# A change to a kernel

A Trainium2 kernel in raw Bass. Each change is traced through the code before it is run; then its result is given, and at the end why.

## The inputs

From the reference program:

~~~python
D_MODEL = 1024
BATCH = 1
SEQ = 256
DEPTH = 4
DEC_BATCH = 1
DEC_SEQ = 64
PAST_LEN = 128
CHUNK = 64
N_MIXERS = 3
N_A = (DEPTH + 2) // 3
N_B = (DEPTH + 1) // 3
N_C = DEPTH // 3
NORM_EPS = 1e-6
ROPE_THETA = 500000.0
Q_BLOCK = 128
A_HEADS = 16
A_HEAD_DIM = 64
A_KV_HEADS = 2
A_ROT = A_HEAD_DIM // 4
IDX_HEADS = 8
IDX_DIM = 64
IDX_ROT = IDX_DIM // 4
TOPK_MAX = 256
A_O_Q = A_HEADS * A_HEAD_DIM
A_O_K = A_O_Q + A_KV_HEADS * A_HEAD_DIM
A_O_V = A_O_K + A_KV_HEADS * A_HEAD_DIM
A_O_QI = A_O_V + IDX_HEADS * IDX_DIM
A_O_KI = A_O_QI + IDX_DIM
A_IN = A_O_KI + IDX_HEADS
B_HEAD_DIM = 64
B_HEADS = D_MODEL // B_HEAD_DIM
B_DECAY_LORA = 64
B_ICL_LORA = 64
B_GATE_LORA = 128
B_GN_EPS = 64e-5
C_HEADS = 16
C_NOPE = 64
C_ROPE = 32
C_V = 64
C_Q_RANK = 512
C_KV_RANK = 256
C_IN = C_Q_RANK + C_KV_RANK + C_ROPE
D_FF = 2816
CONV_W = 3
kernel_name = 'hybrid_dsa_rwkv7_mla_convffn_step'
F32 = jnp.float32
~~~

The reference program's inputs, by name, type and shape:

~~~text
x_prompt: float32 [1, 256, 1024]
x_sample: float32 [1, 64, 1024]
cache_a_k: float32 [2, 1, 128, 2, 64]
cache_a_v: float32 [2, 1, 128, 2, 64]
cache_a_idx: float32 [2, 1, 128, 64]
state_b_wkv: float32 [1, 1, 16, 64, 64]
state_b_shift: float32 [1, 1, 1024]
cache_c_latent: float32 [1, 1, 128, 256]
cache_c_rope: float32 [1, 1, 128, 32]
state_ffn_conv: float32 [4, 1, 2, 5632]
n_mix: float32 [4, 1024]
n_ffn: float32 [4, 1024]
n_final: float32 [1024]
a_w_in: float32 [2, 1024, 1864]
a_w_out: float32 [2, 1024, 1024]
b_mu: float32 [1, 6, 1024]
b_w_rkv: float32 [1, 3, 1024, 1024]
b_w0: float32 [1, 1024]
b_w1: float32 [1, 1024, 64]
b_w2: float32 [1, 64, 1024]
b_a0: float32 [1, 1024]
b_a1: float32 [1, 1024, 64]
b_a2: float32 [1, 64, 1024]
b_g1: float32 [1, 1024, 128]
b_g2: float32 [1, 128, 1024]
b_k_k: float32 [1, 1024]
b_k_a: float32 [1, 1024]
b_r_k: float32 [1, 16, 64]
b_ln_w: float32 [1, 1024]
b_ln_b: float32 [1, 1024]
b_w_out: float32 [1, 1024, 1024]
c_w_in: float32 [1, 1024, 800]
c_g_q: float32 [1, 512]
c_g_kv: float32 [1, 256]
c_w_uq: float32 [1, 512, 1536]
c_w_ukv: float32 [1, 256, 2048]
c_w_out: float32 [1, 1024, 1024]
f_w_up: float32 [4, 1024, 5632]
f_w_conv: float32 [4, 3, 5632]
f_b_conv: float32 [4, 5632]
f_w_down: float32 [4, 2816, 1024]
~~~

## The kernel

This version passes the check below. Parts that the changes do not touch are left out, as marked.

~~~python
from contextlib import ExitStack
import numpy as np
import concourse.bass as bass
from concourse import mybir
F32 = mybir.dt.float32
F32R = mybir.dt.float32r
ALU = mybir.AluOpType
ACT = mybir.ActivationFunctionType
D, KD = 1024, 8
SEQ, DEC, PAST = 256, 64, 128
T = DEC + SEQ
KEYS = PAST + T
DEPTH, DFF = 4, 2816
NF = DFF // 128
TG = T + 2
# ... lines 16 to 19 left out
REPLACED, INVALID, OFF = -3.3e38, -2.0e38, -1e30
A_SCALE, I_SCALE, C_SCALE = 64 ** -0.5, 512 ** -0.5, 96 ** -0.5
DECAY = -float(np.exp(np.float32(-0.5)))
VECS = [("f_w_conv", 4 * 3 * 44), ("f_b_conv", 4 * 44), ("state_ffn_conv", 4 * 2 * 44), ("n_mix", 32), ("n_ffn", 32),
        ("n_final", 8), ("b_mu", 48), ("b_w0", 8), ("b_a0", 8), ("b_k_k", 8), ("b_k_a", 8), ("b_r_k", 8),
        ("b_ln_w", 8), ("b_ln_b", 8), ("state_b_shift", 8), ("c_g_q", 4), ("c_g_kv", 2)]
VOFF, _n = {}, 0
for _name, _rows in VECS:
    VOFF[_name] = _n
# ... lines 29 to 35 stand in the diff
COFF, _n = {}, 0
for _name, _w in CONSTS:
    COFF[_name] = (_n, _w)
    _n += _w
NCONST = _n
def constants():
    c = np.zeros((128, NCONST), np.float32)
    def put(name, a):
        o, w = COFF[name]
# ... lines 45 to 50 stand in the diff
    def tables(rot):
        half = rot // 2
        inv = np.float32(500000.0) ** (-np.arange(half, dtype=np.float32) / np.float32(half))
        ang = (pos[:, None] * inv[None, :]).astype(np.float32)
        return np.cos(ang).T, np.sin(ang).T
    def rotate(rot, base, n, m):
        p = np.zeros((n, m), np.float32)
# ... lines 58 to 63 left out
    place = np.zeros((128, 96), np.float32)
    place[96 + np.arange(32), 64 + np.arange(32)] = 1.0
    put("place", place)
    rot = rotate(32, (64,), 96, 96)
    placed = np.zeros((128, 96), np.float32)
    placed[96:128] = rot[64:96]
    put("place_rot", placed)
    cos, sin = tables(16)
    ca, sa = np.ones((128, T), np.float32), np.zeros((128, T), np.float32)
# ... lines 73 to 75 left out
    put("cos_a", ca)
    put("sin_a", sa)
    cos, sin = tables(32)
    cc, sc = np.ones((96, T), np.float32), np.zeros((96, T), np.float32)
    cc[64:80], cc[80:96], sc[64:80], sc[80:96] = cos, cos, -sin, sin
    put("cos_c", cc)
# ... lines 82 to 107 left out
        self.kind, self.idx, self.kt, self.w, self.loads, self.chunks = kind, idx, kt, w, loads, chunks
# ... lines 109 to 114 left out
def build(nc, i_, o_):
# ... lines 116 to 174 left out
    with ExitStack() as ctx:
# ... lines 176 to 187 left out
        def sem(name):
# ... lines 189 to 191 left out
        V = sb("V", [128, VGROUPS * 128])
# ... lines 193 to 200 left out
        sq = sb("sq", [128, 2, T])
# ... lines 202 to 205 left out
        xn = sb("xn", [128, 2, T])
# ... lines 207 to 217 left out
        def C(name, rows=128):
            o, w = COFF[name]
            return con[0:rows, o:o + w]
        def vcol(name, j):
            return V[:, VOFF[name] + j:VOFF[name] + j + 1]
# ... lines 223 to 231 left out
        gated = take("gated", [128, TG])
# ... lines 233 to 261 left out
        SC = take("SC", [128, 576])
        SW = take("SW", [128, 576])
# ... lines 264 to 289 left out
        HN = take("HN", [128, KD, T])
        XX = take("XX", [128, KD, T])
        AR = take("AR", [128, 2, KD, T])
        LW, R = AR[:, 0, :, :], AR[:, 1, :, :]
        MX = LW
        K = take("K", [128, KD, T])
        A = take("A", [128, KD, T])
        VV = take("VV", [128, KD, T])
        over_s = over + 7 * size([128, KD, T])
        take = region(over_s + size([128, KD, T]))
        G = take("G", [128, KD, T])
        LT = take("LT", [128, T])
        LTg = at("LTg", [128, T], F32, rms_at)
        Dend = take("Dend", [128, KD, 5])
        onemka = take("onemka", [128, KD])
        sho = take("sho", [128, 16])
        shot = take("shot", [16, 128])
        TK = at("TK", [128, 2, T], F32, rms_at)
# ... lines 308 to 323 left out
        SSi = chunk_parts("SSi", sq_at)
# ... lines 325 to 334 left out
        psum = [ctx.enter_context(nc.psum_tensor(f"bank{b}", [128, 512], F32)) for b in range(8)]
        w_raw = [sem("w_raw0"), sem("w_raw1")]
        (w_hi, w_lo, mm_done, con_in, vec_in, x_in, cache_in, stored) = map(
            sem, "w_hi w_lo mm_done con_in vec_in x_in cache_in stored".split())
        (vt_ready, v_copied, xt_ready, x_done, sq_done, ssq_done, ms_done, rms_done, xn_done) = map(
            sem, "vt_ready v_copied xt_ready x_done sq_done ssq_done ms_done rms_done xn_done".split())
        (u_evac, c2_done, hist_done, ust_done, ffn_step, silu_done, g_done, ust_turned, ust_copied) = map(
            sem, "u_evac c2_done hist_done ust_done ffn_step silu_done g_done ust_turned ust_copied".split())
        (tile_evac, perm_done, cos_done, rope_done, turned, turned_in, rows_out, dots_done, relu_done, score_done,
         mask_done, mask_copied) = map(sem, ("tile_evac perm_done cos_done rope_done turned turned_in rows_out dots_done "
                                             "relu_done score_done mask_done mask_copied").split())
        (qk_done, max_done, exp_done, prob_done, pt_turned, pt_act, pt_dve, pv_done, oh_done, ol_done) = map(
            sem, "qk_done max_done exp_done prob_done pt_turned pt_act pt_dve pv_done oh_done ol_done".split())
        rows_turned = sem("rows_turned")
        (swap_done, dve_c, act_c, pool_c, pads_set, y_turned, y_copied, xh_done, rstd_done, u_raw, cosr_done, rows_scaled) = map(
            sem, "swap_done dve_c act_c pool_c pads_set y_turned y_copied xh_done rstd_done u_raw cosr_done rows_scaled".split())
# ... lines 351 to 355 left out
        norm_base = np.cumsum([0] + [n for _, n in NORMS]).tolist()
# ... lines 357 to 367 left out
        class Chain:
            def __init__(self, eng, s):
                self.eng, self.s, self.n = eng, s, 0
            def __call__(self, ins):
                ins.then_inc(self.s, 1)
                self.n += 1
                self.eng.wait_ge(self.s, self.n)
        def gain(j, k):
            name, layer = j
            return vcol(name, layer * 8 + k if name != "n_final" else k)
        GAIN = {}
        for layer in range(DEPTH):
            GAIN[norm_of[layer, "mix"]] = ("n_mix", layer)
            GAIN[norm_of[layer, "ffn"]] = ("n_ffn", layer)
        GAIN[norm_final] = ("n_final", 0)
# ... lines 383 to 390 stand in the diff
        (placed, cqn_done, lat_parts, mla_turned, mla_cached, kc_rope, latf_done) = map(
            sem, "placed cqn_done lat_parts mla_turned mla_cached kc_rope latf_done".split())
        CHUNKS = 5
# ... lines 394 to 494 left out
        def _(pool):
            chain = Chain(pool, pool_c)
# ... lines 497 to 512 left out
            def squares(j, n_tiles=8):
                for k in range(n_tiles):
                    c = norm_base[j] + k + 1
                    pool.wait_ge(sq_done, c)
                    if k == 0:
                        if j:
                            pool.wait_ge(ms_done, j)
                        pool.tensor_copy(ssq[:, :], sq[:, (c - 1) % 2, :]).then_inc(ssq_done, 1)
                    else:
                        pool.wait_ge(ssq_done, c - 1)
                        pool.tensor_tensor(ssq[:, :], ssq[:, :], sq[:, (c - 1) % 2, :], ALU.add).then_inc(ssq_done, 1)
            squares(0)
            def split_lo(n, first, end):
                pool.wait_ge(w_hi, n + 1)
                pool.wait_ge(w_lo, n)
                w_ = slabs[n].kt * slabs[n].w // 4
                for part in range(first, end):
                    c_ = slice(w_ * part, w_ * part + w_)
                    ins = pool.tensor_tensor(lo[n % 2][:, c_], raw[n % 2][:, c_], hi[n % 2][:, c_].bitcast(F32), ALU.subtract)
                if end == 4:
                    ins.then_inc(w_lo, 1)
# ... lines 534 to 543 left out
            def ffn(layer):
# ... lines 545 to 548 left out
                for j in range(2):
                    ins = pool.memset(upad[:, j, :, 66:68], 0.0)
                ins.then_inc(pads_set, 1)
                pool.wait_ge(rstd_done, norm_of[layer, "ffn"] + 1)
                def step(f, j, first):
# ... lines 554 to 558 left out
                    for c, n_ in ((0, 64), (64, SEQ)):
                        cols_ = slice(c + 2 + 2 * (c > 0), c + 2 + 2 * (c > 0) + n_)
                        ins = pool.tensor_tensor(upad[:, j, :, cols_], upad[:, j, :, cols_],
                                                 rstd[:, c:c + n_].rearrange("p (o n) -> p o n", o=1).to_broadcast([128, 2, n_]), ALU.mult)
                    ins.then_inc(u_evac, 1)
                    pool.wait_ge(u_evac, f + (F0 + 1))
                    for seg, c in ((0, 64), (1, TG)):
                        ins = pool.tensor_copy(
                            ust[:, seg, :, :].rearrange("p r (h f) -> p h r f", h=2)[:, :, :, bass.ds(f, 1)].rearrange("p h r f -> p h (r f)"),
                            upad[:, j, :, c:c + 2])
                    ins.then_inc(ust_done, 1)
# ... lines 570 to 575 left out
            def pool_rwkv(layer):
# ... lines 577 to 582 left out
                    pool.dma_start(dst, src).then_inc(lora_in, 16)
                pool.wait_ge(shift_out, 1)
                for z, name in enumerate(("b_shift_sample", "b_shift_prompt")):
# ... lines 586 to 602 stand in the diff
                    pool.tensor_copy(KB[:, :, 0:64], K[:, :, 64 * c:64 * c + 64])
                    pool.tensor_copy(KB[:, :, 64:128], A[:, :, 64 * c:64 * c + 64]).then_inc(kb_done, 1)
                def plus_eye(dst, src):
                    return pool.tensor_tensor(dst[:, :, :], src[:, :, :], over_pairs("eye"), ALU.add)
                def state_out(name, src, s_):
                    dst = o_[name][0, 0].rearrange("(q e) i j -> e i q j", e=2)
                    for e in range(2):
                        pool.dma_start(dst[e], src[64 * e:64 * e + 64, :, :]).then_inc(s_, 16)
                pool.wait_ge(keys_done, KD)
                pool.wait_ge(mm_done, done_after[s0 + 11])
                side_by_side(0)
                taken(pool, "mT", 0)
                plus_eye(P0, MT).then_inc(p0_done, 1)
                side_by_side(1)
                for c in range(CHUNKS):
# ... lines 618 to 630 left out
            def pool_mla(layer):
                E, Rb, Q = E0[layer], R0[layer], Q0[layer]
                pool.wait_ge(x_done, 8 * xs_of[norm_of[layer, "mix"]] + 8)
                chain(pool.memset(cr[:, :], 0.0))
# ... lines 635 to 640 left out
                pool.tensor_tensor(qcos[0:96, Rb % 2, :], qraw[0:96, Rb % 2, :], C("cos_c", 96), ALU.mult).then_inc(cos_done, 1)
# ... lines 642 to 654 left out
            for layer in range(DEPTH):
                mixer, inst = layer % 3, layer // 3
                if mixer == 0:
# ... lines 658 to 666 left out
                    pool.tensor_tensor(sinr[:, :], C("sin_a"), rstd[:, :], ALU.mult).then_inc(cosr_done, 1)
# ... lines 668 to 708 left out
        def _(pe):
            ident, ones = C("ident"), C("ones")
# ... lines 711 to 731 left out
            def mean_square(j):
                pe.wait_ge(ssq_done, norm_base[j + 1])
                pe.matmul(psum[7][:, 0:T], ones, ssq[:, :], start=True, stop=True).then_inc(ms_done, 1)
# ... lines 735 to 845 left out
            def dsa(layer):
# ... lines 847 to 900 left out
                for p in range(PAIRS):
# ... lines 902 to 904 left out
                    g = slice(64 * (p // 4), 64 * (p // 4) + 64)
# ... lines 906 to 909 left out
            def pe_rwkv(layer):
                s0 = first_slab[layer, "mix"]
                pe.wait_ge(shift_set, 1)
                pe.transpose(psum[3][0:16, 0:128], sho[:, :], ident).then_inc(shift_turned, 1)
                pe.wait_ge(lora_in, 96)
                for a in range(3):
                    r_ = (slice(0, 64), slice(64, 128), slice(0, 128))[a]
                    c_ = (slice(0, 64), slice(64, 128), slice(128, 256))[a]
                    for k in range(KD):
                        pe.wait_ge(lora_mix, KD * a + k + 1)
                        last = pe.matmul(psum[4 + a][r_, 0:T], L1[:, k, c_], (LW, A, K)[a][:, k, :], start=(k == 0), stop=(k == KD - 1))
                    last.then_inc(lora_mid, 1)
                def lora_rows(m):
# ... lines 923 to 927 left out
                    for a in range(3):
                        r_ = (slice(0, 64), slice(64, 128), slice(0, 128))[a]
                        pe.matmul(psum[(2, 5)[m % 2] + a][:, 0:T], L2[r_, int(a == 2), 128 * m:128 * m + 128], (LTg if a == 2 else LT)[r_, :],
                                  start=True, stop=True).then_inc(lora_out, 1)
# ... lines 932 to 948 stand in the diff
                    if i >= 2:
                        pe.wait_ge(rkv_evac, i - 1)
# ... lines 951 to 953 left out
                    if i < 4:
                        lora_rows(2 * i)
# ... lines 956 to 961 stand in the diff
                def bank_free(name, c):
                    z = PE_AT[name, c] - 1
# ... lines 964 to 966 left out
                def col(q):
                    return slice(64 * q, 64 * q + 64)
# ... lines 969 to 975 left out
                def turn_heads(name, c, src):
                    out = bank_free(name, c)
                    for q in range(PAIRS):
                        for r_ in HALF:
                            last = pe.matmul(out[r_, col(q)], src[r_, q, :], ident[r_, r_], start=True, stop=True, skip_group_check=True)
# ... lines 981 to 983 left out
                def key_products(c):
                    heads("mT", c, of(A, c), of(MX, c))
                    heads("m", c, of(MX, c), of(A, c))
# ... lines 987 to 1064 left out
                    turn_heads("yt", c, YN)
                pe.wait_ge(state_in, 32)
                pe.wait_ge(rkv_evac, 24)
# ... lines 1068 to 1074 stand in the diff
                turns(0)
                for c in range(CHUNKS):
                    more = c + 1 < CHUNKS
# ... lines 1078 to 1130 left out
            def pe_mla(layer):
# ... lines 1132 to 1145 left out
                pe.matmul(psum[1][0:96, 0:T], C("place_rot"), kpe, start=True, stop=True).then_inc(perm_done, 1)
# ... lines 1147 to 1227 left out
        def _(act):
            chain = Chain(act, act_c)
            def split_hi(n, n_expr=None, raw_count=None):
                s_ = slabs[n]
                act.wait_ge(w_raw[n % 2], raw_after[n] if raw_count is None else raw_count)
                if n_expr is None:
                    if n >= 2:
                        act.wait_ge(mm_done, done_after[n - 2])
                else:
                    act.wait_ge(mm_done, n_expr)
                w_ = s_.kt * s_.w
                act.activation(hi[n % 2][:, 0:w_], raw[n % 2][:, 0:w_], ACT.Copy).then_inc(w_hi, 1)
# ... lines 1240 to 1242 left out
            def square(j, k, src, wait):
# ... lines 1244 to 1247 left out
                act.activation(sq[:, (c - 1) % 2, :], src, ACT.Square).then_inc(sq_done, 1)
            def root(j):
                act.wait_ge(ms_done, j + 1)
                n_ = 128.0 * NORMS[j][1]
                act.activation(rms[:, :], psum[7][:, 0:T], ACT.Sqrt, bias=eps_col, scale=1.0 / n_).then_inc(rms_done, 1)
# ... lines 1253 to 1261 left out
            def exps(q):
                act.wait_ge(max_done, q + 1)
                for u, (a, b) in enumerate(UNITS):
                    ins = act.activation(LS(q)[:, a:b], LS(q)[:, a:b], ACT.Exp, scale=-1.0,
                                         bias=negmax[:, slot(q), u:u + 1], accum_out=sums[:, slot(q), u:u + 1])
                ins.then_inc(exp_done, 1)
# ... lines 1268 to 1283 left out
            def ffn(layer):
# ... lines 1285 to 1294 left out
                def step(f, j, n_later, raw_count, mm_free, first, tile0):
# ... lines 1296 to 1299 left out
                    for h in range(2):
                        act.copy(upad[:, j, h, 2:66], ps[h][:, 0:64])
                        ins = act.copy(upad[:, j, h, 68:TG + 2], ps[h][:, 64:T])
                    ins.then_inc(u_raw, 1)
# ... lines 1304 to 1310 left out
                    for h in range(2):
                        ins = act.activation(conv[:, j, h, :], upad[:, j, h, 2:TG + 2], ACT.Identity,
                                             scale=V[:, bass.ds(f + (w_ + NF * h), 1)], bias=V[:, bass.ds(f + (b_ + NF * h), 1)])
                    ins.then_inc(c2_done, 1)
# ... lines 1315 to 1328 left out
                def down(m, k, raw2, mm2, sq_wait):
# ... lines 1330 to 1336 left out
                    act.activation(sq[:, (norm_base[jn] + k) % 2, :], xT[:, bass.ds(m, 1), :].rearrange("p o n -> p (o n)"), ACT.Square).then_inc(sq_done, 1)
# ... lines 1338 to 1407 left out
            def act_rwkv(layer):
                s0 = first_slab[layer, "mix"]
                done = done_after[s0 - 1]
                split_hi(s0 + 1)
                act.wait_ge(shift_turned, 1)
                act.copy(shot[:, :], psum[3][0:16, 0:128]).then_inc(shift_out, 1)
                def high(j, k):
                    act.wait_ge(mix_raw, KD * j + k + 1)
                    act.copy((XH, XH2, XH)[j][:, k, :], xn[:, k % 2, :]).then_inc(mix_hi, 1)
# ... lines 1417 to 1419 left out
                def middle(a):
                    r_ = (slice(0, 64), slice(64, 128), slice(0, 128))[a]
                    act.wait_ge(lora_mid, a + 1)
                    act.activation((LTg if a == 2 else LT)[r_, :], psum[4 + a][r_, 0:T], (ACT.Tanh, ACT.Copy, ACT.Sigmoid)[a]
                                   ).then_inc(lora_act, 1)
                def lora_rows(m):
                    for a in range(3):
                        act.wait_ge(lora_out, 3 * m + a + 1)
                        ps = psum[(2, 5)[m % 2] + a][:, 0:T]
                        if a < 2:
                            act.activation((LW, A)[a][:, m, :], ps, ACT.Sigmoid, bias=vcol(("b_w0", "b_a0")[a], m)).then_inc(lora_evac, 1)
                        else:
                            act.copy(G[:, m, :], ps).then_inc(lora_evac, 1)
                def tile(i):
                    act.wait_ge(mm_done, done + i + 1)
                    act.copy((K, R, VV)[i // 8][:, i % 8, :], psum[i % 2][:, 0:T]).then_inc(rkv_evac, 1)
                def key_squares(m):
                    if m >= 2:
# ... lines 1438 to 1452 stand in the diff
                highs(0, 1, 8)
                middle(2)
                for i in range(4):
                    tile(i)
                    if i % 2:
                        split_hi(s0 + i // 2 + 2)
                    lora_rows(2 * i)
# ... lines 1460 to 1478 stand in the diff
                act.wait_ge(cc_done, KD)
# ... lines 1480 to 1507 stand in the diff
                def y_squares(c):
                    taken(act, "y", c)
                    act.activation(YS[:, :, :], YC[:, :, :], ACT.Square).then_inc(y_sq, 1)
                def y_roots(c):
                    act.wait_ge(y_var, c + 1)
                    act.activation(yroot[:, :], vsum[:, :], ACT.Sqrt, bias=C("eps")[:, 1:2], scale=1.0 / 64).then_inc(y_root, 1)
# ... lines 1514 to 1516 left out
                def turned_parts(c):
                    for e in range(2):
                        evac_part(f"T{e}", c, KBt[c % 2][:, e, :, :], slice(0, 128))
                    for e in range(2):
                        evac_part(f"vt{e}", c, UV[c % 2][0:64, e, :, :], slice(0, 64))
# ... lines 1522 to 1531 stand in the diff
                    if d == 1:
                        evac("rhs", d, RH)
                    evac("m2T", c, N2)
                    if c and d != 1:
                        evac("rhs", d, RH)
                    evac("m4", c, Md)
# ... lines 1538 to 1543 stand in the diff
                    evac("qT", c, N2)
                    if c:
                        y_squares(d)
# ... lines 1547 to 1556 left out
                split_hi(first_slab[layer, "out"])
                evac("x1", c, X1)
                evac_part("u0", c, UV[c % 2][64:128, 0, :, :], slice(64, 128))
# ... lines 1560 to 1563 left out
            def act_mla(layer):
# ... lines 1565 to 1571 left out
                for t in range(7):
                    if t in (0, 2, 4):
                        split_hi(s0 + t // 2 + 1)
# ... lines 1575 to 1632 left out
        def _(dve):
            chain = Chain(dve, dve_c)
            def split_lo(n, count=None):
                s_ = slabs[n]
                dve.wait_ge(w_hi, n + 1 if count is None else count)
                w_ = s_.kt * s_.w
                dve.tensor_tensor(lo[n % 2][:, 0:w_], raw[n % 2][:, 0:w_], hi[n % 2][:, 0:w_].bitcast(F32),
                                  ALU.subtract).then_inc(w_lo, 1)
            def scale_of(j):
                dve.wait_ge(rms_done, j + 1)
                dve.reciprocal(rstd[:, :], rms[:, :]).then_inc(rstd_done, 1)
# ... lines 1644 to 1666 left out
            def maxima(q, masks, scale):
# ... lines 1668 to 1673 left out
                for u, (a, b) in enumerate(UNITS):
                    ins = dve.tensor_tensor_reduce(LS(q)[:, a:b], src[u], masks[u], -scale, 3.0e38, ALU.add, ALU.min,
                                                   negmax[:, slot(q), u:u + 1])
                ins.then_inc(max_done, 1)
            def probs(q):
                dve.wait_ge(exp_done, q + 1)
                chain(dve.reciprocal(rsum[:, slot(q), 0:5], sums[:, slot(q), 0:5]))
                for u, (a, b) in enumerate(UNITS):
                    ins = dve.tensor_scalar(LS(q)[:, a:b], LS(q)[:, a:b], rsum[:, slot(q), u:u + 1], None, ALU.mult)
                ins.then_inc(prob_done, 1)
# ... lines 1684 to 1699 left out
            def ffn(layer):
                F0 = NF * layer
                u0, d0 = first_slab[layer, "up"], first_slab[layer, "down"]
                def gate(f, j):
                    dve.wait_ge(silu_done, f + F0)
                    dve.tensor_tensor(gated[:, :], silu[:, :], conv[:, 1 - j, 1, :], ALU.mult).then_inc(ffn_step, 1)
# ... lines 1706 to 1708 left out
                    dve.tensor_copy(gh, gated[:, :]).then_inc(ffn_step, 1)
                    dve.wait_ge(ffn_step, (f + (F0 - 1)) * 6 + 6)
                    dve.tensor_tensor(gl, gated[:, :], gh.bitcast(F32), ALU.subtract).then_inc(g_done, 1)
# ... lines 1712 to 1758 left out
            def dsa(layer):
# ... lines 1760 to 1778 left out
                for h in range(8):
# ... lines 1780 to 1782 left out
                    for z, n_, a, b in parts:
                        w_ = WI[0:n_, wi_of[z], h:h + 1]
                        if h == 0:
                            ins = dve.tensor_scalar(SC[0:n_, a:b], relu[0:n_, 0, a:b], w_, None, ALU.mult)
                        else:
                            ins = dve.scalar_tensor_tensor(out=SC[0:n_, a:b], in0=relu[0:n_, h % 2, a:b], scalar=w_,
                                                           in1=SC[0:n_, a:b], op0=ALU.mult, op1=ALU.add)
                    ins.then_inc(score_done, 1)
# ... lines 1791 to 1794 left out
                for r in range(8):
                    live = parts if r < 6 else parts[:2]
                    for z, n_, a, b in live:
                        ins = dve.max(top8[0:n_, z, :], SW[0:n_, a:b])
                    chain(ins)
                    for z, n_, a, b in live:
                        ins = dve.match_replace(SW[0:n_, a:b], top8[0:n_, z, :], SW[0:n_, a:b], REPLACED)
# ... lines 1802 to 1828 left out
            def dve_rwkv(layer):
# ... lines 1830 to 1832 left out
                for k in range(KD):
                    ins = dve.scalar_tensor_tensor(out=HN[:, k, :], in0=xT[:, k, :], scalar=gain(GAIN[j], k), in1=rstd[:, :],
# ... lines 1835 to 1837 left out
                dve.tensor_copy(sho[:, 8:16], HN[:, :, T - 1]).then_inc(shift_set, 1)
                chain(dve.tensor_tensor(XX[:, :, 1:T], HN[:, :, 0:T - 1], HN[:, :, 1:T], ALU.subtract))
                dve.tensor_tensor(XX[:, :, 0], V[:, VOFF["state_b_shift"]:VOFF["state_b_shift"] + 8], HN[:, :, 0], ALU.subtract)
                chain(dve.tensor_scalar(XX[:, :, 64], HN[:, :, 64], -1.0, None, ALU.mult))
                ka = V[:, VOFF["b_k_a"]:VOFF["b_k_a"] + 8]
                dve.tensor_scalar(onemka[:, :], ka, -1.0, 1.0, ALU.mult, ALU.add)
                def mixed(dst, k, mu):
                    return dve.scalar_tensor_tensor(out=dst, in0=XX[:, k, :], scalar=vcol("b_mu", 8 * mu + k),
                                                    in1=HN[:, k, :], op0=ALU.mult, op1=ALU.add)
                for a, mu in enumerate((1, 4, 5)):
                    for k in range(KD):
                        mixed((LW, A, K)[a][:, k, :], k, mu).then_inc(lora_mix, 1)
                def mix(j, first, end):
                    lows = (XL, XL2, XL)[j]
                    def low(k):
                        dve.wait_ge(mix_hi, KD * j + k + 1)
                        dve.tensor_tensor(lows[:, k, :], xn[:, k % 2, :], (XH, XH2, XH)[j][:, k, :].bitcast(F32), ALU.subtract
                                          ).then_inc(mix_done, 1)
                    for k in range(first, end):
                        if KD * j + k >= 2:
                            dve.wait_ge(mix_done, KD * j + k - 1)
                        mixed(xn[:, k % 2, :], k, (2, 0, 3)[j]).then_inc(mix_raw, 1)
# ... lines 1860 to 1863 left out
                split_lo(s0 + 1)
                split_lo(s0 + 2)
                dve.wait_ge(lora_out, 24)
                mix(1, 0, 4)
# ... lines 1868 to 1898 stand in the diff
                        dve.wait_ge(hs_done, KD + m - 1)
                    dve.scalar_tensor_tensor(out=xn[:, m % 2, :], in0=R[:, m, :], scalar=vcol("b_r_k", m), in1=K[:, m, :],
                                             op0=ALU.mult, op1=ALU.mult).then_inc(bonus_in, 1)
# ... lines 1902 to 1927 stand in the diff
                    dve.wait_ge(rec_pe, PE_AT[name, c])
                    return bank(name, c)
                def masked(name, c, dst, mask):
# ... lines 1931 to 1940 left out
                def state_step(c):
                    b_, new = ready("z", c), Z[(c + 1) % 2]
                    end = over_rows(Dend[:, :, c])
                    if c == 1:
                        done(dve.tensor_tensor(new[:, :, :], b_, end, ALU.mult))
                    else:
                        chain(dve.tensor_tensor(new[:, :, :], b_, Z[c % 2][:, :, :], ALU.add))
                        done(dve.tensor_tensor(new[:, :, :], new[:, :, :], end, ALU.mult))
                def centre(c):
                    b_ = ready("y", c)
                    chain(dve.tensor_reduce(ysum[:, :], b_, mybir.AxisListType.X, ALU.add))
# ... lines 1952 to 1960 left out
                def gated_rows(c):
                    cols_ = slice(64 * c, 64 * c + 64)
                    ins = dve.tensor_tensor(YS[:, :, :], ready("yt", c), G[:, :, cols_], ALU.mult)
# ... lines 1964 to 1980 left out
                for c in range(CHUNKS):
# ... lines 1982 to 1998 left out
                        normalise(d)
                    if more:
                        joint(c + 1)
# ... lines 2002 to 2008 stand in the diff
                dve.wait_ge(rec_pe, PE_AT["y", c - 1])
                split_lo(first_slab[layer, "out"])
                u_part(c)
# ... lines 2012 to 2017 left out
            def dve_mla(layer):
                s0 = first_slab[layer, "mix"]
                E, Rb, Q = E0[layer], R0[layer], Q0[layer]
                split_lo(s0 + 1)
                scale_of(norm_of[layer, "mix"])
                for t in range(7):
# ... lines 2024 to 2026 left out
                    if t in (1, 3):
                        split_lo(s0 + 2 + t // 2)
                dve.wait_ge(perm_done, 1)
                dve.tensor_tensor(qsin[0:96, Rb % 2, :], psum[1][0:96, 0:T], C("sin_c", 96), ALU.mult).then_inc(swap_done, 1)
# ... lines 2031 to 2102 left out
def kernel(**inputs):
# ... lines 2104 to 2106 left out
    arrays, ins, outs = {}, {}, {}
    for name in _NAMES:
        a = np.ascontiguousarray(inputs[name])
        arrays[f"in_{name}"] = a
        ins[name] = nc.dram_tensor(f"in_{name}", a.shape, F32, kind="ExternalInput").ap()
    arrays["in_const"] = constants()
    ins["const"] = nc.dram_tensor("in_const", arrays["in_const"].shape, F32, kind="ExternalInput").ap()
    for name, shape in _OUTS:
        outs[name] = nc.dram_tensor(f"out_{name}", shape, F32, kind="ExternalOutput").ap()
# ... lines 2116 to 2118 left out
~~~

## The check

Each version is built for the chip and then run in the instruction-level simulator with its race detector on. The run must end, and the outputs must be finite and agree with the reference within bounds. A version can fail by a data race, a semaphore race, a deadlock, NaN or inf, wrong values, a read of memory that it has not written, or a refusal by the build. The simulator fills memory that was never written with NaN and refuses most reads of bytes that still belong to an earlier tile. The race detector takes semaphore waits and drains, with what follows from them, as order. Queue order serves between TensorE's matmuls and transposes, except in the row-tile case below; on another engine it does not order a compute instruction's write after an earlier compute instruction's read, whatever the distance. It also counts as data races, when nothing orders them, two engines on one PSUM bank and 32-partition quadrant, reads included; two matmuls from different row tiles of one tiling mode into one bank and quadrant; and two Pool instructions in which different Q7 cores both read or both write the same 16 partitions, the cores being counted from each operand's start partition. A wait on an engine's compute instruction covers its earlier compute instructions. Most reads of SBUF or PSUM bytes last written under another tensor's name are refused, padding included.

## Change 1, to the kernel above

~~~diff
--- before.py
+++ after.py
@@ -29,7 +29,7 @@
     _n += _rows
 NVEC = _n
 VGROUPS = -(-NVEC // 128)
-CONSTS = [("ident", 128), ("ones", 128), ("headsum", 128), ("place", 96),
+CONSTS = [("ident", 128), ("ones", 128), ("headsum", 128), ("pairsum", 32), ("pairfan", 128), ("place", 96),
           ("place_rot", 96), ("cos_a", T), ("sin_a", T), ("cos_c", T), ("sin_c", T), ("valid0", 128),
           ("valid1", 256), ("off0", 128), ("off1", 256), ("m_diag", 64), ("mt_diag", 64), ("m_off", 64),
           ("mt_strict", 64), ("mt_incl", 64), ("eye", 64), ("scan_keep", T), ("zero", 192), ("eps", 3)]
@@ -45,6 +45,12 @@
         c[:a.shape[0], o:o + w] = a
     put("ident", np.eye(128))
     put("ones", np.ones((128, 128)))
+    pick, fan = np.zeros((128, 32)), np.zeros((128, 128))
+    for e in range(2):
+        pick[64 * e:64 * e + 64, e] = 1.0
+        fan[e::32, 64 * e:64 * e + 64] = 1.0
+    put("pairsum", pick)
+    put("pairfan", fan)
     h = np.arange(128) // 64
     put("headsum", (h[:, None] == h[None, :]).astype(np.float32))
     pos = np.concatenate([PAST + np.arange(DEC), np.arange(SEQ)]).astype(np.float32)
@@ -383,8 +389,8 @@
         TILES = ((0, 64), (64, 128), (192, 128))
         (mix_done, rkv_evac, lora_in, lora_mid, lora_act, lora_out, lora_evac, shift_set, shift_turned, shift_out) = map(
             sem, "mix_done rkv_evac lora_in lora_mid lora_act lora_out lora_evac shift_set shift_turned shift_out".split())
-        (lora_mix, mix_raw, mix_hi, cc_done, decay_done, kk_sq, hs_done, hs_root, kk_used, gain_done, keys_done, bonus_in, bonus_out) = map(
-            sem, "lora_mix mix_raw mix_hi cc_done decay_done kk_sq hs_done hs_root kk_used gain_done keys_done bonus_in bonus_out".split())
+        (mx_done, lora_mix, mix_raw, mix_hi, cc_done, decay_done, kk_sq, hs_done, hs_root, hs_inv, fanned, kk_used, gain_done, keys_done, bonus_in, bonus_out) = map(
+            sem, "mx_done lora_mix mix_raw mix_hi cc_done decay_done kk_sq hs_done hs_root hs_inv fanned kk_used gain_done keys_done bonus_in bonus_out".split())
         (state_in, rec_begun, rec_pe, rec_act, rec_dve, kb_done, p0_done, iqt_done, y_sq, y_var, y_root, y_normed, y_parts) = map(
             sem, "state_in rec_begun rec_pe rec_act rec_dve kb_done p0_done iqt_done y_sq y_var y_root y_normed y_parts".split())
         state_stored, gate_done = sem("state_stored"), sem("gate_done")
@@ -586,17 +592,16 @@
                     store(o_[name][0, 0].rearrange("(k q) -> k q", q=128), shot[8 * z:8 * z + 8, :])
                 state = i_["state_b_wkv"][0, 0].rearrange("(q e) i j -> e i q j", e=2)
                 for m in range(KD):
+                    pool.wait_ge(gain_done, m + 1)
+                    pool.tensor_tensor(A[:, m, :], A[:, m, :], XX[:, m, :], ALU.mult)
                     pool.wait_ge(kk_used, m + 1)
-                    pool.tensor_tensor(A[:, m, :], A[:, m, :], XX[:, m, :], ALU.mult)
-                    pool.wait_ge(gain_done, m + 1)
-                    chain(pool.tensor_tensor(K[:, m, :], K[:, m, :], TK[:, m % 2, :], ALU.mult))
+                    chain(pool.tensor_tensor(K[:, m, :], K[:, m, :], sq[:, m % 2, :], ALU.mult))
                     pool.tensor_tensor(K[:, m, :], K[:, m, :], XX[:, m, :], ALU.mult)
                     pool.wait_ge(rkv_evac, KD + m + 1)
                     pool.tensor_tensor(R[:, m, :], R[:, m, :], HN[:, m, :], ALU.mult).then_inc(keys_done, 1)
-                    if m == 5:
-                        pool.wait_ge(hs_done, KD)
-                        for e in range(2):
-                            pool.dma_start(SSi[64 * e:64 * e + 64, :, :], state[e]).then_inc(state_in, 16)
+                pool.wait_ge(keys_done, KD)
+                for e in range(2):
+                    pool.dma_start(SSi[64 * e:64 * e + 64, :, :], state[e]).then_inc(state_in, 16)
                 def side_by_side(c):
                     if c:
                         pool.wait_ge(rec_pe, PE_AT["T1", c - 1])
@@ -932,17 +937,23 @@
                 def key_sums(m):
                     if m == 0:
                         pe.wait_ge(lora_evac, 24)
+                    pe.wait_ge(kk_sq, m + 1)
+                    j = 32 * (m % 4)
+                    pe.matmul(psum[2 + m // 4][j:j + 32, 0:T], C("pairsum"), sq[:, m % 2, :], start=True, stop=True).then_inc(hs_done, 1)
+                def key_fans(m):
+                    pe.wait_ge(hs_inv, m // 4 + 1)
                     if m >= 2:
-                        pe.wait_ge(hs_root, m - 1)
-                    pe.wait_ge(kk_sq, m + 1)
-                    pe.matmul(psum[2 + m % 2][:, 0:T], C("headsum"), sq[:, m % 2, :], start=True, stop=True).then_inc(hs_done, 1)
+                        pe.wait_ge(kk_used, m - 1)
+                    j = slice(32 * (m % 4), 32 * (m % 4) + 32)
+                    pe.matmul(psum[4 + m % 2][:, 0:T], C("pairfan")[j, :], TK[j, m // 4, :], start=True, stop=True).then_inc(fanned, 1)
                 def bonus_sums(m):
                     if m >= 2:
                         pe.wait_ge(bonus_out, m - 1)
                     pe.wait_ge(bonus_in, m + 1)
-                    pe.matmul(psum[4 + m % 2][:, 0:T], C("headsum"), xn[:, m % 2, :], start=True, stop=True).then_inc(hs_done, 1)
-                sums_at = {13: (0, 1), 14: (2, 3), 15: (4, 5), 16: (6, 7)}
-                bonus_at = {19: (0,), 20: (1,), 21: (2, 3), 22: (4, 5), 23: (6, 7)}
+                    pe.matmul(psum[6 + m % 2][:, 0:T], C("headsum"), xn[:, m % 2, :], start=True, stop=True).then_inc(hs_done, 1)
+                sums_at = {5: (0, 1), 6: (2, 3), 7: (4, 5), 8: (6, 7)}
+                fans_at = {12: (0, 1), 13: (2, 3), 14: (4, 5), 15: (6, 7)}
+                bonus_at = {18: (0,), 19: (1,), 20: (2, 3), 21: (4,), 22: (5, 6), 23: (7,)}
                 for i in range(24):
                     n, j = s0 + i // 2, i // 8
                     ready(n)
@@ -956,6 +967,8 @@
                         lora_rows(2 * i + 1)
                     for m in sums_at.get(i, ()):
                         key_sums(m)
+                    for m in fans_at.get(i, ()):
+                        key_fans(m)
                     for m in bonus_at.get(i, ()):
                         bonus_sums(m)
                 HALF = (slice(0, 64), slice(64, 128))
@@ -1068,7 +1081,8 @@
                 turn_heads("s0", 0, SSi)
                 pe.wait_ge(keys_done, KD)
                 pe.wait_ge(rkv_evac, 24)
-                pe.wait_ge(hs_root, KD)
+                pe.wait_ge(hs_root, 2)
+                pe.wait_ge(mx_done, KD)
                 key_products(0)
                 pe.wait_ge(bonus_out, KD)
                 joint(0)
@@ -1438,15 +1452,16 @@
                         act.wait_ge(hs_done, m - 1)
                     act.wait_ge(rkv_evac, m + 1)
                     act.activation(sq[:, m % 2, :], K[:, m, :], ACT.Square, scale=vcol("b_k_k", m)).then_inc(kk_sq, 1)
-                def key_roots(m):
-                    act.wait_ge(hs_done, m + 1)
-                    if m >= 2:
-                        act.wait_ge(kk_used, m - 1)
-                    act.activation(xn[:, m % 2, :], psum[2 + m % 2][:, 0:T], ACT.Sqrt).then_inc(hs_root, 1)
+                def key_roots(g):
+                    act.wait_ge(hs_done, 4 * g + 4)
+                    act.activation(TK[:, g, :], psum[2 + g][:, 0:T], ACT.Sqrt).then_inc(hs_root, 1)
                 def key_gain(m):
                     if m >= 2:
                         act.wait_ge(keys_done, m - 1)
-                    act.activation(TK[:, m % 2, :], A[:, m, :], ACT.Identity, scale=vcol("b_k_a", m), bias=onemka[:, m:m + 1]).then_inc(gain_done, 1)
+                    act.activation(sq[:, m % 2, :], A[:, m, :], ACT.Identity, scale=vcol("b_k_a", m), bias=onemka[:, m:m + 1]).then_inc(gain_done, 1)
+                def gate_scale(m):
+                    act.wait_ge(bonus_out, m + 1)
+                    act.activation(G[:, m, :], G[:, m, :], ACT.Copy, scale=vcol("b_ln_w", m)).then_inc(gate_done, 1)
                 middle(0)
                 high(0, 0)
                 middle(1)
@@ -1460,19 +1475,27 @@
                     lora_rows(2 * i + 1)
                 highs(1, 0, 4)
                 tile(4)
+                key_squares(0)
+                key_squares(1)
                 highs(1, 4, 8)
                 tile(5)
                 split_hi(s0 + 4)
+                key_squares(2)
+                key_squares(3)
                 tile(6)
+                key_squares(4)
+                key_squares(5)
+                key_roots(0)
                 tile(7)
                 highs(2, 0, 4)
                 split_hi(s0 + 5)
+                key_squares(6)
+                key_squares(7)
                 tile(8)
                 highs(2, 4, 8)
+                key_roots(1)
                 tile(9)
                 split_hi(s0 + 6)
-                key_squares(0)
-                key_squares(1)
                 tile(10)
                 tile(11)
                 split_hi(s0 + 7)
@@ -1480,28 +1503,32 @@
                 act.wait_ge(mix_done, 24)
                 chain(act.activation(XX[:, :, :], HN[:, :, :], ACT.Exp, scale=-DECAY))
                 act.activation(HN[:, :, :], HN[:, :, :], ACT.Exp, scale=DECAY).then_inc(decay_done, 1)
-                tile(12)
                 key_gain(0)
                 key_gain(1)
+                tile(12)
                 tile(13)
                 split_hi(s0 + 8)
-                for i in range(14, 18):
-                    m = 2 * (i - 14)
-                    key_roots(m)
-                    key_roots(m + 1)
-                    if m + 3 < KD:
-                        key_squares(m + 2)
-                        key_squares(m + 3)
+                key_gain(2)
+                tile(14)
+                key_gain(3)
+                tile(15)
+                split_hi(s0 + 9)
+                key_gain(4)
+                tile(16)
+                key_gain(5)
+                tile(17)
+                split_hi(s0 + 10)
+                key_gain(6)
+                tile(18)
+                key_gain(7)
+                tile(19)
+                split_hi(s0 + 11)
+                gated = 0
+                for i in range(20, 24):
                     tile(i)
-                    if i % 2:
-                        split_hi(s0 + i // 2 + 2)
-                    if m + 3 < KD:
-                        key_gain(m + 2)
-                        key_gain(m + 3)
-                for i in range(18, 24):
-                    tile(i)
-                    if i == 19:
-                        split_hi(s0 + 11)
+                    while gated < i - 18:
+                        gate_scale(gated)
+                        gated += 1
                 def evac(name, c, dst):
                     act.wait_ge(rec_pe, PE_AT[name, c])
                     act.copy(dst[:, :, :], bank(name, c)).then_inc(rec_act, 1)
@@ -1522,10 +1549,6 @@
                 act.wait_ge(keys_done, KD)
                 evac("s0", 0, Z[0])
                 turned_parts(0)
-                act.wait_ge(bonus_out, KD)
-                for m in range(KD):
-                    ins = act.activation(G[:, m, :], G[:, m, :], ACT.Copy, scale=vcol("b_ln_w", m))
-                ins.then_inc(gate_done, 1)
                 for c in range(CHUNKS):
                     d = c - 1
                     evac("m2", c, N1)
@@ -1538,6 +1561,9 @@
                     evac("m4T", c, MT)
                     if c:
                         evac("x1", d, X1)
+                    else:
+                        for m in range(5, KD):
+                            gate_scale(m)
                     evac("m8", c, N1)
                     if c:
                         evac_part("u0", d, UV[d % 2][64:128, 0, :, :], slice(64, 128))
@@ -1868,31 +1894,34 @@
                 split_lo(s0 + 3)
                 mix(1, 4, 8)
                 split_lo(s0 + 4)
+                def inverse(g):
+                    dve.wait_ge(hs_root, g + 1)
+                    chain(dve.tensor_scalar(TK[:, g, :], TK[:, g, :], 1e-12, None, ALU.max))
+                    dve.reciprocal(TK[:, g, :], TK[:, g, :]).then_inc(hs_inv, 1)
+                inverse(0)
                 dve.wait_ge(mm_done, done_after[s0 + 3])
                 mix(2, 0, 4)
                 split_lo(s0 + 5)
                 mix(2, 4, 8)
                 split_lo(s0 + 6)
+                inverse(1)
                 dve.wait_ge(lora_evac, 24)
                 dve.wait_ge(mix_done, 24)
                 for k in range(KD):
                     dve.tensor_tensor_scan(HN[:, k, :], C("scan_keep"), LW[:, k, :], 0.0, ALU.mult, ALU.add).then_inc(cc_done, 1)
                 split_lo(s0 + 7)
-                dve.wait_ge(decay_done, 1)
-                dve.tensor_copy(Dend[:, :, :], HN[:, :, 63:T:64])
                 def chunks(t, a, b):
                     return t.rearrange("p (c n) -> p c n", n=64)[:, :, a:b]
                 def key_heads(m):
-                    dve.wait_ge(hs_root, m + 1)
-                    t = xn[:, m % 2, :]
-                    chain(dve.tensor_scalar(t, t, 1e-12, None, ALU.max))
-                    chain(dve.reciprocal(t, t))
-                    chain(dve.scalar_tensor_tensor(out=t, in0=K[:, m, :], scalar=vcol("b_k_k", m), in1=t, op0=ALU.mult, op1=ALU.mult))
-                    dve.scalar_tensor_tensor(out=chunks(MX[:, m, :], 1, 64), in0=chunks(t, 1, 64), scalar=-1.0,
+                    dve.wait_ge(fanned, m + 1)
+                    dve.scalar_tensor_tensor(out=MX[:, m, :], in0=K[:, m, :], scalar=vcol("b_k_k", m), in1=psum[4 + m % 2][:, 0:T],
+                                             op0=ALU.mult, op1=ALU.mult).then_inc(kk_used, 1)
+                def key_decay(m):
+                    dve.wait_ge(keys_done, m + 1)
+                    chain(dve.tensor_tensor(A[:, m, :], MX[:, m, :], A[:, m, :], ALU.mult))
+                    dve.scalar_tensor_tensor(out=chunks(MX[:, m, :], 1, 64), in0=chunks(MX[:, m, :], 1, 64), scalar=-1.0,
                                              in1=chunks(HN[:, m, :], 0, 63), op0=ALU.mult, op1=ALU.mult)
-                    dve.tensor_scalar(chunks(MX[:, m, :], 0, 1), chunks(t, 0, 1), -1.0, None, ALU.mult)
-                    dve.wait_ge(gain_done, m + 1)
-                    dve.tensor_tensor(A[:, m, :], t, A[:, m, :], ALU.mult).then_inc(kk_used, 1)
+                    dve.tensor_scalar(chunks(MX[:, m, :], 0, 1), chunks(MX[:, m, :], 0, 1), -1.0, None, ALU.mult).then_inc(mx_done, 1)
                 def bonus_rows(m):
                     dve.wait_ge(keys_done, m + 1)
                     if m >= 2:
@@ -1902,26 +1931,35 @@
                 def bonus(m):
                     dve.wait_ge(hs_done, KD + m + 1)
                     dve.wait_ge(rkv_evac, 16 + m + 1)
-                    chain(dve.tensor_tensor(XX[:, m, :], psum[4 + m % 2][:, 0:T], VV[:, m, :], ALU.mult))
+                    chain(dve.tensor_tensor(XX[:, m, :], psum[6 + m % 2][:, 0:T], VV[:, m, :], ALU.mult))
                     dve.scalar_tensor_tensor(out=XX[:, m, :], in0=XX[:, m, :], scalar=vcol("b_ln_b", m), in1=G[:, m, :],
                                              op0=ALU.add, op1=ALU.mult).then_inc(bonus_out, 1)
-                key_heads(0)
-                key_heads(1)
+                dve.wait_ge(cc_done, KD)
+                for m in range(4):
+                    key_heads(m)
                 split_lo(s0 + 8)
-                key_heads(2)
-                key_heads(3)
-                split_lo(s0 + 9)
                 for m in range(4, 8):
                     key_heads(m)
+                dve.wait_ge(decay_done, 1)
+                dve.tensor_copy(Dend[:, :, :], HN[:, :, 63:T:64])
+                dve.wait_ge(kk_used, KD)
+                def keys_and_rows(m):
+                    key_decay(m)
+                    bonus_rows(m)
+                keys_and_rows(0)
+                keys_and_rows(1)
+                split_lo(s0 + 9)
+                bonus(0)
+                keys_and_rows(2)
                 split_lo(s0 + 10)
-                dve.wait_ge(kk_used, KD)
-                bonus_rows(0)
-                bonus_rows(1)
-                split_lo(s0 + 11)
-                for m in range(KD):
+                bonus(1)
+                keys_and_rows(3)
+                for m in range(2, KD):
+                    if m == 3:
+                        split_lo(s0 + 11)
                     bonus(m)
                     if m + 2 < KD:
-                        bonus_rows(m + 2)
+                        keys_and_rows(m + 2)
                 def done(ins):
                     ins.then_inc(rec_dve, 1)
                 def ready(name, c):
@@ -2002,7 +2040,7 @@
                     dve.wait_ge(iqt_done, c + 1)
                     added("h", c, HT, IQT)
                     if c == 1:
-                        dve.wait_ge(gate_done, 1)
+                        dve.wait_ge(gate_done, KD)
                     if c:
                         gated_rows(d)
                 c = CHUNKS - 1
~~~

### Trace

1. Hunks in order.
- Constants: `pairsum` (32 columns) and `pairfan` (128 columns) join `con`, 640 bytes more per partition, with their fill.
- Semaphores: `mx_done`, `hs_inv`, `fanned` are new.
- Pool: order of `gain_done`/`kk_used` waits; the gain moves from `TK` to `sq`; the `SSi` load moves after `keys_done`.
- PE: `key_sums` goes to 32-partition slices of banks 2, 3; `key_fans` uses banks 4, 5; `bonus_sums` moves to 6, 7; schedules change; waits become `hs_root` 2 and `mx_done` KD.
- ACT: `key_roots(g)` writes `TK`, `key_gain` writes `sq`, `gate_scale(m)` increments `gate_done` per tile; the order changes.
- DVE: `inverse(g)`, `key_heads`, `key_decay`, new order; `gate_done` KD.

2. Operands of `key_sums`. The stationary operand is 128×32, the moving one 128×320, the output `psum[2 + m // 4][j:j + 32, 0:T]` with j = 0, 32, 64, 96. The Trainium skill's tensor engine page permits start partitions 0/32/64/96 and makes the output's start the column tile. Does `start=True` for m=1 wipe m=0? The PSUM page clears only the quadrants written, and each m owns one quadrant. All four use the full row range, so no row tiles differ. 320 fp32 fit one bank.

3. Operands of `key_fans`. Stationary `C("pairfan")[j, :]` is 32×128 and moving `TK[j, m // 4, :]` is 32×320; both start at the same partition. Output bank 4+m%2 gets different row tiles from m=0 (rows 0) and m=2 (rows 64). `pe.wait_ge(kk_used, m - 1)` for m=2 needs 1, which `key_heads(0)` posts after `fanned` 1, so the two are ordered and the DVE read is finished.

4. Values. Bank row 32·(m%4)+e holds the sum for head half e; the other 30 rows are 0 because `pick` is zero there. Sqrt gives 0, max 1e-12, reciprocal 1e12, then times 0.0 in `fan` gives 0. `fan[e::32, 64e:64e+64]` marks rows e, 32+e, 64+e, 96+e, so each quadrant slice broadcasts its own two sums. This equals the old normalisation.

5. Who wrote the bytes read? `TK` shares `rms_at` with `LTg`. `key_roots(0)` writes all 128 partitions of `TK[:, 0, :]` from bank 2, whose four quadrants were filled by m=0..3 (`hs_done` 4). `LTg`'s last reader is `lora_rows` on PE, and `key_sums(0)` waits `lora_evac` 24, so `hs_done` covers it. `TK[:, 1, :]` likewise after `hs_done` 8. `rstd`'s last printed reader there is the `HN` statement, long before.

6. Does `key_gain` overwrite `sq` while PE reads it? m=0 and 1 have no own wait, but ACT passed `key_roots(1)`, with `hs_done` 8, which covers all sums. m=2 waits `keys_done` 1, posted after Pool's chained `K*sq` of m=0; m=7 waits 6. `SSi` at `sq_at`: the DMA now follows `pool.wait_ge(keys_done, KD)`, later than every `sq` read.

7. `A`, `K`, `MX`. Pool waits `gain_done` m+1 before rewriting `A`, so `key_gain` has read it; that same wait covers the ACT exponentials of `XX` and `HN`. `K` waits for `kk_used`. `key_decay` waits `keys_done` m+1; its chained `A = MX*A` finishes before `MX` is rewritten, and `dve.wait_ge(kk_used, KD)` covers the earlier `MX` writes. The chunk forms act on disjoint columns 0 and 1..63, with in-place operands identical. The product MX·a·XX equals the old t·a·XX. `key_heads` overwrites `LW` after `cc_done` KD. One PSUM input per DVE instruction is within the PSUM page's rule.

8. Deadlock, early part. PE i=5 needs `kk_sq` 1, 2: ACT gives them after tile(4), before tile(5). i=6 needs 3, 4: given before tile(6), their `hs_done` 1, 2 coming from i=5. i=7 needs 5, 6; given before tile(7). i=8 needs 7, 8; given before tile(8), waiting `hs_done` 5, 6 from i=7. DVE `inverse(0)` needs `key_roots(0)`, after tile(6); PE i=6, 7 use slab s0+3, already split. ACT's `highs(2, 0, 4)` come after that root. No cycle.

9. Middle part. i=12 fans need `hs_inv` 1. i=13 fan 2 needs `kk_used` 1: DVE is at `key_heads` after `split_lo(s0 + 7)`, whose high part precedes tile(12). ACT `key_gain(2)` needs `keys_done` 1, fed by fan 0 and tile 8. i=14 fan 4 needs `kk_used` 3. i=15 fan 6 needs `kk_used` 5, after `split_lo(s0 + 8)`, whose high half ACT issues before `key_gain(2)` once i=13's matmuls are done. `key_gain(7)` needs `keys_done` 6: `kk_used` 6, tile 13. Closed.

10. Last part. i=18 needs slab s0+9: DVE splits it after `keys_and_rows(1)` (`keys_done` 2). `bonus(0)` needs `hs_done` 9 from i=18 and tile 16. i=20 runs sums 2, 3 with `bonus_out` 1, 2 and `bonus_in` 3, 4, all before DVE waits `hs_done` 11. `split_lo(s0 + 11)` needs ACT past tile(19), where no gate wait stands. i=22: sum 6 needs `bonus_out` 5 (tile 20, sum 4 at i=21) and `bonus_in` 7. i=23: sum 7 needs `bonus_out` 6 (tile 21). ACT's while-loop gates 2, 3, 4, 5 tiles after tiles 20 to 23, needing `bonus_out` up to 5, while `bonus(4)` needs only tile 20. No cycle. The remaining three run at c=0; DVE waits `gate_done` KD = 8 = 5+3, and only layer 1 uses this mixer.

11. `xn`: `bonus_rows(0)` writes it after `mix_done` 24, which covers the low copies, and those waited `mix_hi`. Those from m=2 on wait `hs_done` KD+m-1.

12. Could the recurrence meet `bonus` in banks 6, 7? `turn_heads("s0", ...)` and `key_products(0)` are issued before `pe.wait_ge(bonus_out, KD)`, while DVE may still read bank 6 or 7. The bank table of `bank(name, c)` is left out. The waits hint at the layout: `rkv_evac` 24 (banks 0, 1) stands before `s0`, `hs_root` (banks 2, 3) before the products, and `bonus_out` before `joint`. Nothing printed puts the first three in 6 or 7, but nothing printed excludes it. Banks 4, 5 are covered for the products by `mx_done` KD, which follows all `key_heads`.

13. Space: 640 bytes more in `con`; the total cannot be formed from printed lines.

14. Weighing. Every printed wait closes and values agree. The riskiest new access is the gain stored in `sq`, closed by `key_roots(1)`'s `hs_done` 8 and by `keys_done` m-1. The residual doubt is the unseen bank map for `s0`, `mT` and `m` against the bonus banks, which would be a data race, then start partition 96 or space at build. The forecast is a pass.

Verdict before the run: it passes the check (chance of passing: 73 in 100).

### Result

The version failed with a data race.

~~~text
RaceCondition: Single-core race (core 0)
READ(A_121) without proper synchronization with prior op WRITE(A_121) which is DVE instruction #665, but this READ is only synchronized with DVE instructions through #662.
Prior Instruction I-13938 : DVE TensorTensor wait:S[keys_done]>=8 out=[dt.float32@A_121_set+2240:[[2560, 128], [1, 320]]] in=[dt.float32@AR_119_set+2240:[[5120, 128], [1, 320]], dt.float32@A_121_set+2240:[[2560, 128], [1, 320]]] op=AluOpType.mult  update:S[dve_c]++1
Current Instruction I-1135 :  PL TensorCopy out=[dt.float32@KB_149_set+64:[[1024, 128], [128, 8], [1, 64]]] in=[dt.float32@A_121_set:[[2560, 128], [320, 8], [1, 64]]]  update:S[kb_done]++1
~~~

## Trying a fix

Pool's `TensorCopy` into `KB` reads `A` columns 0 to 63 while ordered only behind DVE #662. DVE #665 writes tile 7: offset 2240 is 7·320, and it waits `keys_done` 8. It is `A = MX*A` in `key_decay(7)`. `side_by_side(0)` waits `keys_done` KD, which was enough while DVE multiplied `A` before Pool posted it. The change moved that product behind `dve.wait_ge(keys_done, m + 1)`, so Pool's wait now precedes it. Pool needs `mx_done` KD, whose increment follows the chained product. ACT's `keys_done` wait before evacuating `s0` has the same slip: `key_decay(7)` still reads `HN` then, and `Z[0]` or the `turned_parts` buffers likely reuse finished storage. PE already waits `mx_done` before the products, but not before `s0`. Both places therefore get the wait.

~~~diff
--- before.py
+++ after.py
@@ -615,4 +615,5 @@
                         pool.dma_start(dst[e], src[64 * e:64 * e + 64, :, :]).then_inc(s_, 16)
                 pool.wait_ge(keys_done, KD)
+                pool.wait_ge(mx_done, KD)
                 pool.wait_ge(mm_done, done_after[s0 + 11])
                 side_by_side(0)
@@ -1548,4 +1549,5 @@
                         evac_part(f"vt{e}", c, UV[c % 2][0:64, e, :, :], slice(0, 64))
                 act.wait_ge(keys_done, KD)
+                act.wait_ge(mx_done, KD)
                 evac("s0", 0, Z[0])
                 turned_parts(0)
~~~

`mx_done` 8 comes from a DVE instruction after every chained `A` product, so the copy is ordered. Neither wait closes a cycle: `key_decay(7)` needs `bonus(5)`, whose sum 5 at i=22 and tile 21 need no recurrence work, and ACT has by then passed tile 23. Counts and space stay unchanged. The remaining risk is the left-out bank map, with `s0`, `mT` and `m` issued before `bonus_out` KD, and left-out aliases. A pass is likelier than not. Chance of passing: 77 in 100.

The patched version passed the check.

The run confirms that the race on `A` is gone; it was not run on a chip. Pool's wait cures the fault. ACT's place does not have the same slip, and its added wait is redundant. `bonus_sums(7)` at i=23 waits `bonus_in` 8, which DVE posts after `key_decay(7)`. PE issues the `s0` turns after that loop, and `evac` waits `rec_pe` for them, so the `s0` evacuation already followed the last `key_decay` work. That `Z[0]` or the `turned_parts` buffers share storage with `HN` is a guess at left-out lines, and the order does not depend on it. The printed lines show no other place to mend.

## Why change 1 failed

The deciding rule is in the Trainium skill's overview: engines run in parallel unless a semaphore orders them. Before the change, the product's own `kk_used` increment led through Pool to `keys_done`. Tiles 0 to 6 stay ordered through `mm_done`, because sum 6 waits `bonus_in` 7 before i=23; tile 7 has no such path. A chip could copy stale columns of it into `KB`.

The trace in hindsight. Step 7 is where the race was missed, by omission. It rightly said "its chained `A = MX*A` finishes before `MX` is rewritten" and checked the product only against earlier accesses and within DVE. It did not list the later reader of `A` on Pool.

Two printed lines were enough: `pool.tensor_copy(KB[:, :, 64:128], A[:, :, 64 * c:64 * c + 64])` and the `pool.wait_ge(keys_done, KD)` before `side_by_side(0)`. PE received `pe.wait_ge(mx_done, KD)` before `key_products(0)`, a hint that `keys_done` alone no longer covered `A`; Pool received no such wait.

Step 14's "Every printed wait closes" is not refuted as a statement about deadlock, but waits that all end do not show that every pair of accesses is ordered. Its forecast of a pass is false, the gain in `sq` was not the riskiest new access, and its residual doubt pointed at the wrong place. The patched version touches no PE bank or wait and passed the check, so the conflict that step 12 feared did not show.

To carry over. When a change moves a buffer's last write from before a semaphore's increment to after it, check every later read or write of that buffer on another engine that still relies on that old semaphore, not only those whose waits the change edits.
